# A change to a kernel

A Trainium2 kernel in raw Bass. Each change is traced through the code before it is run; then its result is given, and at the end why.

## The inputs

From the reference program:

~~~python
D_MODEL = 1024
BATCH = 1
SEQ = 256
DEPTH = 2
HEAD_DIM = 64
N_HEADS_A = 8
N_HEADS_B = 8
N_KV_B = 2
GQA_GROUP = N_HEADS_B // N_KV_B
DILATED_BRANCHES = ((128, 1), (512, 4), (2048, 16))
SWA_WINDOW = 128
BLK = 128
ROPE_THETA = 10000.0
D_FF = 3584
N_EXPERTS = 8
TOP_K = 2
RMS_EPS = 1e-5
WIDTH_A = N_HEADS_A * HEAD_DIM
WIDTH_B = N_HEADS_B * HEAD_DIM
KV_WIDTH_B = N_KV_B * HEAD_DIM
MIX_WIDTH = WIDTH_A + WIDTH_B
IN_SIZES = (WIDTH_A, WIDTH_A, WIDTH_A, WIDTH_B, KV_WIDTH_B, KV_WIDTH_B)
IN_WIDTH = sum(IN_SIZES)
IN_SPLITS = tuple(int(c) for c in np.cumsum(IN_SIZES)[:-1])
N_DENSE = (DEPTH + 1) // 2
N_MOE = DEPTH // 2
DEPTH_2 = 1
CTX_LEN = 256
GRID_W = 64
N_HEADS = 8
D_ATTN = N_HEADS * 2 * HEAD_DIM
D_HYENA = D_MODEL
SHORT_CONV = 3
FILTER_EMB = 33
FILTER_ORDER = 64
DECAY_TARGET = 1e-2
FAST_DECAY_PCT = 0.3
SLOW_DECAY_PCT = 1.5
D_FF_2 = 2816
Q_BLOCK = 128
N_MOD = 9
N_PROJ = 3 * D_HYENA + 3 * D_ATTN + 2 * D_MODEL
EPS = 1e-6
_drawn_inputs = setup_inputs
def setup_inputs(seed=0):
    out = dict(first_inputs(seed))
    for name, value in second_inputs(seed + 1).items():
        if name != "x":
            out[name + "_2"] = value
    return out
def setup_inputs(seed=0):
    import zlib
    import numpy as np
    out = dict(_drawn_inputs(seed))
    spreads = {}
    factors = {'mix_norm_a': 3.757,
     'mix_norm_b': 3.913,
     'sinks': 4.783,
     'ffn_norm': 3.191,
     'final_norm': 2.795,
     'b_ada_2': 3.733,
     'norm_g_2': 4.8,
     'hy_conv_b_2': 36.881,
     'filt_b1_2': 4.479,
     'filt_b2_2': 4.377,
     'filt_b3_2': 3.135,
     'filt_freq_2': 8.0,
     'lambda_k1_2': 24.632,
     'subln_g_2': 64.0,
     'lambda_q2_2': 3.835,
     'lambda_k2_2': 6.613}
    for name, (base, spread) in spreads.items():
        noise = np.random.default_rng([zlib.crc32(name.encode()), seed]).standard_normal(out[name].shape)
        drawn = base * np.exp(spread * noise) if base else spread * noise
        out[name] = jnp.asarray(drawn.astype(out[name].dtype))
    for name, factor in factors.items():
        out[name] = (out[name] * factor).astype(out[name].dtype)
    return out
~~~

## The kernel

This version passes the check below. Parts that the changes do not touch are left out, as marked.

~~~python
import math
from contextlib import ExitStack
import numpy as np
import concourse.bass as bass
from concourse import mybir
F32 = mybir.dt.float32
F32R = mybir.dt.float32r
I32 = mybir.dt.int32
U32 = mybir.dt.uint32
ALU = mybir.AluOpType
ACT = mybir.ActivationFunctionType
X = mybir.AxisListType.X
P = 128
SEQ = 256
D = 1024
KC = D // P
TILES = SEQ // P
HD = 64
# ... lines 19 to 23 left out
BW = 512
FB = 256
NB1 = FF // FB
NB2 = FF2 // FB
NADA = 9 * D // BW
SCALE = HD ** -0.5
# ... lines 30 to 36 left out
def shape_constants():
    L = SEQ
# ... lines 39 to 61 left out
    half = HD // 2
# ... lines 63 to 67 left out
    ss = np.stack([-s, s], 2).reshape(L, HD)
# ... lines 69 to 71 left out
    tt = t[:, None]
# ... lines 73 to 109 left out
def build(nc, t, out, AT1, N1, AT2, N2):
    ctx = ExitStack()
    with ctx:
        def sb(name, shape, dt=F32):
            return ctx.enter_context(nc.sbuf_tensor(name, shape, dt))
        def sem(name):
            return ctx.enter_context(nc.semaphore(name))
# ... lines 117 to 126 left out
        xn = sb("xn", [P, TILES, D])
# ... lines 128 to 133 left out
        gateG = sb("gateG", [P, 4, D])
        fnrow = sb("fnrow", [P, D])
# ... lines 136 to 146 left out
        ss = sb("ss", [P, 4])
        std = sb("std", [P, 4])
        rr = sb("rr", [P, 4])
# ... lines 150 to 163 left out
        with nc.sbuf_tensor("xs", [P, 2, KC, SEQ], F32R) as xs:
# ... lines 165 to 170 left out
        hds = sb("hds", [P, 2, 2, FB // P, P], F32R)
# ... lines 172 to 183 left out
        S = [ar(3584, 4, 384), ar(5120, 4, 384)]
# ... lines 185 to 196 left out
        def down_home(p, b):
            return by_rows(xs[:, 0, :, :] if p["name"] == "ff0x" else hTR[:, :, :]), by_rows(ringH[:, b % 2, :, :])
# ... lines 199 to 243 left out
        ps = ctx.enter_context(nc.psum_tensor("ps", [P, 8, 512], F32))
# ... lines 245 to 252 left out
        ident_in, consts_in, vecs_in, ctx_in, rows_in, pos_in = (sem(n) for n in ("ident_in", "consts_in", "vecs_in", "ctx_in", "rows_in", "pos_in"))
        x_in = [sem(f"x_in{tt}") for tt in range(TILES)]
        c2_in, w4_in, filt_in, rope2_in = (sem(n) for n in ("c2_in", "w4_in", "filt_in", "rope2_in"))
        A_full = [[sem(f"A_full{s}{h}") for h in range(2)] for s in range(2)]
        B_full = [sem(f"B_full{s}") for s in range(2)]
        A_lo_free = sem("A_lo_free")
        tile_done = sem("tile_done")
        vt_done, vt_copied, c_silu = sem("vt_done"), sem("vt_copied"), sem("c_silu")
        row_copied, spread, spread_copied, gain_in, pool_step, mods_ready = (sem(n) for n in ("row_copied", "spread", "spread_copied", "gain_in", "pool_step", "mods_ready"))
        act_step, dve_step = sem("act_step"), sem("dve_step")
        ang_ready, table_ready = sem("ang_ready"), sem("table_ready")
        x_ready, x_tile, eps_ready = sem("x_ready"), sem("x_tile"), sem("eps_ready")
        pn_std, pn_xn, pn_tp, pn_hi, pn_lo = (sem(n) for n in ("pn_std", "pn_xn", "pn_tp", "pn_hi", "pn_lo"))
        nrm_std, nrm_xn, nt_tp, nt_act, nt_dve = (sem(n) for n in ("nrm_std", "nrm_xn", "nt_tp", "nt_act", "nt_dve"))
        pj_act, pj_dve = sem("pj_act"), sem("pj_dve")
        silu_done, h_ready, tp_done, hdT_ready, down_done, acc_free = (sem(n) for n in ("silu_done", "h_ready", "tp_done", "hdT_ready", "down_done", "acc_free"))
        A_high, A_split = sem("A_high"), sem("A_split")
        B_high, B_low = sem("B_high"), sem("B_low")
        hd_high = sem("hd_high")
        xs_high, xs_split, xr_high, xr_split, xg_high, xg_split = (sem(n) for n in ("xs_high", "xs_split", "xr_high", "xr_split", "xg_high", "xg_split"))
        gcol_ready = sem("gcol_ready")
        rope_ready, qt_tp, qt_act, qt_dve = (sem(n) for n in ("rope_ready", "qt_tp", "qt_act", "qt_dve"))
        sc_done, nm_ready, e_ready, p_ready = (sem(n) for n in ("sc_done", "nm_ready", "e_ready", "p_ready"))
        pt_done, pt_act, pt_dve, pv_done, o_done = (sem(n) for n in ("pt_done", "pt_act", "pt_dve", "pv_done", "o_done"))
        rt_done, rt_ready, rt_exp = sem("rt_done"), sem("rt_ready"), sem("rt_exp")
        slot_mm, most_ready, col_ready, sel_ready, selg_ready = (sem(n) for n in ("slot_mm", "most_ready", "col_ready", "sel_ready", "selg_ready"))
        gathered, xg_ready, selg_tp, selgT_ready, mixed_back, added = (sem(n) for n in ("gathered", "xg_ready", "selg_tp", "selgT_ready", "mixed_back", "added"))
        f_mm, f_arg, f_sin, f_dec, f_h = (sem(n) for n in ("f_mm", "f_arg", "f_sin", "f_dec", "f_h"))
        k_mm, k_copied, rn_mm = sem("k_mm"), sem("k_copied"), sem("rn_mm")
        z_used, ut_tp, ut_copied, u_mm, y_ready, i_mm, i_used = (sem(n) for n in ("z_used", "ut_tp", "ut_copied", "u_mm", "y_ready", "i_mm", "i_used"))
        lam_ready, sl_sq, sl_std = sem("lam_ready"), sem("sl_sq"), sem("sl_std")
        s2_mm, s2_max, s2_exp, s2_p, s2_tp, s2_pt, s2_pv, s2_o = (sem(n) for n in ("s2_mm", "s2_max", "s2_exp", "s2_p", "s2_tp", "s2_pt", "s2_pv", "s2_o"))
        gates_open = sem("gates_open")
        y_mixed = sem("y_mixed")
# ... lines 287 to 293 stand in the diff
        A_LANDED, TILES_THROUGH, landed, through = [], [], [[0, 0], [0, 0]], 0
        SPLIT = {}
        def take(nb, loads, tiles):
            nonlocal a, through
            for _ in range(nb):
# ... lines 299 to 303 left out
        def proj(name, nb, tiles=2, by="both", split=False):
            nonlocal ja, jd, q
            ph[name] = dict(a=a, nb=nb, ja=ja, jd=jd, td=through, tiles=tiles, by=by, q=q, name=name)
            q += nb if split else 0
            take(nb, 1, tiles)
            ja += {"both": nb * tiles // 2, "act": nb * tiles}.get(by, 0)
            jd += {"both": nb * tiles // 2, "dve": nb * tiles}.get(by, 0)
        def ffn(name, nb, times=1, loads=2):
# ... lines 312 to 376 left out
        def pairs(eng, nb, first=0, straight=False):
# ... lines 378 to 390 left out
        def blocks(eng, nb, body, head=1):
# ... lines 392 to 404 left out
        def ffn_count(p, T, e, i, u, tt, back=0):
            return e * (2 * p["nb"]) + i * 4 + (2 * u + (tt + 1) * (2 // T) - 2 * back + p["s"])
        def thru(p, T, e, i, u, tt, back=0):
# ... lines 408 to 420 left out
            def done(self, ins):
                ins.then_inc(self.sm, 1)
                self.n += 1
                self.eng.wait_ge(self.sm, self.n)
        block = ctx.enter_context(nc.Block())
        @block.sync
        def _(sp):
# ... lines 428 to 448 left out
            def load_ffn(p, wg, wu, wd, e=0, ring=None, also=None):
                nb = p["nb"]
                vd = wd.rearrange("(k p) n -> p k n", p=P)
                def A(n, i, u):
                    a0 = p["a"] + u
                    for h in range(2):
                        if isinstance(i, int) and i == 0 and a0 - 2 not in SPLIT:
                            half_free(a0, h)
                        else:
                            sp.wait_ge(A_split, e * (2 * nb) + i * 4 + (2 * (p["q"] + u) - 3 + h))
                        sl = slice(4 * h, 4 * h + 4)
                        sp.dma_start(ringA[:, a0 % 2, sl, 0:FB], w2d(wg)[:, sl, bass.ds(n * FB, FB)]).then_inc(A_full[a0 % 2][h], 16)
                        sp.dma_start(ringA[:, a0 % 2, sl, FB:BW], w2d(wu)[:, sl, bass.ds(n * FB, FB)]).then_inc(A_full[a0 % 2][h], 16)
                def B(n, i, u):
                    b0 = p["b"] + u
                    v = e * nb + i * 2 + (b0 - 1)
                    if started(v):
                        sp.wait_ge(B_low, v)
# ... lines 467 to 490 left out
            def load_experts(p, wg, wu, wd):
                nb = p["nb"]
                def A(e, i, u):
                    a0 = p["a"] + u
                    for h in range(2):
                        if isinstance(e, int) and isinstance(i, int) and i == 0:
                            half_free(a0, h)
                        else:
                            sp.wait_ge(A_split, e * (2 * nb) + i * 4 + (2 * (p["q"] + u) - 3 + h))
                        sl = slice(4 * h, 4 * h + 4)
                        sp.dma_start(ringA[:, a0 % 2, sl, :], w2d((wg, wu)[u](e))[:, sl, bass.ds(i * BW, BW)]).then_inc(A_full[a0 % 2][h], 16)
                def B(e, i, u):
                    n, b0 = i * 2 + u, p["b"] + u
                    v = e * nb + i * 2 + (b0 - 1)
                    if started(v):
                        sp.wait_ge(B_low, v)
# ... lines 507 to 522 left out
            rows = [("attn_norm", 16), ("ffn_norm", 16), ("mix_norm_a", 8), ("mix_norm_b", 8), ("norm_g_2", 48),
# ... lines 524 to 537 left out
            for l in range(2):
                wi = t["w_in"][l * D:(l + 1) * D, :]
                p = ph[f"in{l}"]
                for n in range(5):
                    if l or n:
                        load_A(p["a"] + n, n, wi, FB if n == 4 else BW)
                    if l == 0 and n == 1:
                        sp.dma_start(fnrow[:, :], t["final_norm"].partition_broadcast(P)).then_inc(rows_in, 16)
# ... lines 546 to 567 left out
            for n, nm in enumerate(("filt_b1_2", "filt_b2_2", "filt_b3_2", "filt_freq_2")):
# ... lines 569 to 571 left out
            sp.dma_start(xn[0:64, :, :].rearrange("p a b -> p (a b)"), t["filt_w4_2"]).then_inc(w4_in, 16)
# ... lines 573 to 576 left out
            for n, nm in enumerate(("lambda_q1_2", "lambda_k1_2", "lambda_q2_2", "lambda_k2_2")):
# ... lines 578 to 581 left out
            load_proj(ph["q2"], t["w_in_2"], 3 * D)
            load_proj(ph["kv2"], t["w_in_2"], 4 * D)
            load_proj(ph["gt2"], t["w_in_2"], 6 * D)
            load_proj(ph["dao"], t["w_da_out_2"])
            load_proj(ph["wo"], t["w_o_2"])
# ... lines 587 to 595 stand in the diff
            tr = nc.tensor.transpose
            def idle_products(n):
                for _ in range(n):
                    mm(ps[:, 0, :], ident, c1[:, 0:BW], start=True, stop=True)
            def norm(c):
                for k in range(KC):
# ... lines 602 to 606 left out
                    for tt in range(TILES):
                        last = tr(ps[:, 2 + k % 2, tt * P:(tt + 1) * P], xn[:, tt, k * P:(k + 1) * P], ident)
# ... lines 609 to 612 left out
            def turn_rows(nm, tt, hf):
                p = PN[nm]
                pe.wait_ge(pn_xn, p["xn"] + (2 * hf + tt if p["mixed"] else tt) + 1)
# ... lines 616 to 620 left out
            def project_split(p, nm, after):
                nb, T = p["nb"], p["tiles"]
# ... lines 623 to 625 left out
                for n in range(nb):
                    a0 = p["a"] + n
                    cols = FB if nb % 2 and n == nb - 1 else BW
                    for tt in range(T):
                        if n >= 2:
                            pe.wait_ge(*emptied(p, n // 2 - 1, n % 2, tt))
                        for h in range(2):
# ... lines 633 to 642 left out
                            if h == 0:
                                after(n, tt)
                        m.then_inc(tile_done, 1)
            def project(p, lhs, bank=lambda u, tt: 4 + 2 * u + tt, last_cols=BW, between=None):
                nb, T = p["nb"], p["tiles"]
# ... lines 648 to 650 left out
                for n, i, u in pairs(pe, nb, straight=not p["ja"]):
                    a0 = p["a"] + u
                    cols = last_cols if nb % 2 and isinstance(n, int) and n == nb - 1 else BW
                    for tt in range(T):
                        if not (isinstance(n, int) and n < 2):
                            pe.wait_ge(*emptied(p, i - 1, u, tt))
                        for k in range(KC):
                            if tt == 0 and k % 4 == 0:
                                pe.wait_ge(A_full[a0 % 2][k // 4], i * 16 + A_LANDED[a0])
                            m = mm(ps[:, bank(u, tt), 0:cols], lhs(tt, k), ringA[:, a0 % 2, k, 0:cols], start=k == 0, stop=k == KC - 1)
                            if tt == T - 1 and k == 3:
                                m.then_inc(A_lo_free, 1)
# ... lines 663 to 669 stand in the diff
                        for h in range(2):
                            if tt == 0:
                                pe.wait_ge(A_split, 2 * p["q"] + h + 1)
                            rows_split(rows, tt, h)
                            for k in range(4 * h, 4 * h + 4):
                                for n, (l, r) in enumerate(((0, 0), (0, 1), (1, 0))):
                                    m = mm(ps[:, tt, :], lhs(l, tt, k), As[:, h, r, k % 4, :], start=k == 0 and n == 0, stop=k == KC - 1 and n == 2)
                            if h == 1:
                                m.then_inc(tile_done, 1)
                            elif tt == 0:
                                for hf in range(2):
                                    turn_rows(rows, 1, hf)
                            else:
                                m.then_inc(A_lo_free, 1)
                def gu(i, u, h):
                    a_ = e * (2 * nb) + i * 4 + (2 * (p["q"] + u) + h + 1)
                    for tt in range(T):
# ... lines 687 to 691 left out
                        if tt == 0:
                            pe.wait_ge(A_split, a_)
                            if isinstance(i, int) and i == 0 and u == 0:
                                pe.wait_ge(xsm, ready + h)
                        for k in range(4 * h, 4 * h + 4):
                            for n, (l, r) in enumerate(((0, 0), (0, 1), (1, 0))):
                                m = mm(ps[:, bank, :], lhs(l, tt, k), As[:, h, r, k % 4, :], start=k == 0 and n == 0, stop=k == KC - 1 and n == 2)
                        if h == 1:
                            m.then_inc(tile_done, 2 // T)
                    if h == 0:
                        m.then_inc(A_lo_free, 1)
                def turn(i, u):
                    for tt in range(T):
                        pe.wait_ge(h_ready, ffn_count(p, T, e, i, u, tt))
                        v = ffn_count(p, T, e, i, u, tt, 1)
                        if started(v):
                            pe.wait_ge(hdT_ready, v)
# ... lines 709 to 714 stand in the diff
                        buf = tt if T == 2 else u
                        if first and tt == 0 and (p["f"] or not isinstance(e, int)):
                            pe.wait_ge(acc_free, e + p["f"])
                        pe.wait_ge(hdT_ready, ffn_count(p, T, e, i, u, tt))
                        if tt == 0:
                            pe.wait_ge(B_low, e * nb + i * 2 + (p["b"] + u + 1))
                        for q in range(2):
                            for n, (l, r) in enumerate(((0, 0), (0, 1), (1, 0))):
                                for half in range(2):
                                    w = Bs[:, q, r, :] if weights is None else weights[r][:, q, :]
                                    m = mm(ps[:, 4 + 2 * tt + half, :], hds[:, buf, l, q, :], w[:, half * 512:(half + 1) * 512],
                                           start=first and q == 0 and n == 0, stop=q == 1 and n == 2, skip_group_check=True)
                        m.then_inc(down_done, 2 // T)
                def body(i, u, last):
                    lead = leads and isinstance(i, int) and i == 0 and u == 0
                    prev = (i, 0) if u else (i - 1, 1)
                    if lead and rows:
# ... lines 732 to 734 left out
                    if turns_free and isinstance(i, int):
                        turns_free(2 * i + u)
                    if not lead:
                        turn(*prev)
                    gu(i, u, 1)
                    if last and drains:
# ... lines 741 to 747 stand in the diff
                        after(2 * i + u)
                blocks(pe, nb, body, head)
            moe = ph["moe"]
            def gate_or_up(e, i, u, h, T, lhs, ready, rows_split_):
                for tt in range(T):
                    bank = u if T == 1 else 2 * u + tt
                    if h == 0:
                        full, half = ffn_count(moe, 2, e, i - 1, 1, 1), ffn_count(moe, 2, e, i, 0, tt, 1)
                        if T == 2 and u == 0 and started(half):
                            pe.wait_ge(hdT_ready, half)
                        if started(full):
                            pe.wait_ge(h_ready if u else silu_done, full)
                    if tt == 0:
                        pe.wait_ge(A_split, e * (2 * NB1) + i * 4 + (2 * (moe["q"] + u) + h + 1))
                        if isinstance(i, int) and i == 0 and u == 0:
                            pe.wait_ge(rows_split_, ready + h)
                    for k in range(4 * h, 4 * h + 4):
                        for n, (l, r) in enumerate(((0, 0), (0, 1), (1, 0))):
                            m = mm(ps[:, bank, :], lhs(l, tt, k), As[:, h, r, k % 4, :], start=k == 0 and n == 0, stop=k == KC - 1 and n == 2)
                    if h == 1:
                        m.then_inc(tile_done, 2 // T)
                if h == 0:
                    m.then_inc(A_lo_free, 1)
            def turn_part(e, i, u, T, bank=2, follows=True):
                for tt in range(T):
                    pe.wait_ge(h_ready, ffn_count(moe, T, e, i, 1, tt))
                    v = ffn_count(moe, T, e, i, u, tt, 1)
                    if follows and started(v):
                        pe.wait_ge(hdT_ready, v)
# ... lines 777 to 780 left out
            def down_part(e, i, u, T, weights=None, qs=range(2)):
                first = isinstance(i, int) and i == 0 and u == 0
                for tt in range(T):
                    if first and tt == 0:
                        pe.wait_ge(acc_free, e + moe["f"])
                    pe.wait_ge(hdT_ready, ffn_count(moe, T, e, i, u, tt))
                    if tt == 0:
                        pe.wait_ge(B_low, e * NB1 + i * 2 + (moe["b"] + u + 1))
# ... lines 789 to 793 left out
                    if 1 in qs:
                        m.then_inc(down_done, 2 // T)
# ... lines 796 to 827 left out
            def expert(e):
                first, final = isinstance(e, int) and e == 0, isinstance(e, int) and e == NE - 1
                def after(n):
# ... lines 831 to 858 left out
            def spread_row(n, bank=1):
# ... lines 860 to 868 left out
                else:
                    for q, (g, who) in enumerate(GATE_OF[m]):
                        pe.wait_ge(spread_copied, units_before(n) + q)
                        mm(ps[:, bank, :], k1("pick")[:, who * P:(who + 1) * P], arow[:, n % 2, :], start=True, stop=True).then_inc(spread, 1)
# ... lines 873 to 886 left out
            def heads(l):
                def head(h):
# ... lines 889 to 892 left out
                def turn_heads(c):
# ... lines 894 to 897 left out
                    for tt in range(TILES):
                        rows = qkv[:, tt, c * P:(c + 1) * P] if c < 8 else qkv[:, tt, 1536 + (c - 8) * P:1536 + (c - 7) * P] if c < 12 else kdup[:, tt, (c - 12) * P:(c - 11) * P]
# ... lines 900 to 975 left out
            split_stream = lambda l, tt, k: xs[:, l, k, tt * P:(tt + 1) * P]
# ... lines 977 to 1168 left out
            def project_late(p, first, lhs):
                for n in range(p["nb"]):
                    G = first + n
                    for h in range(2):
# ... lines 1173 to 1175 left out
                        for tt in range(TILES):
# ... lines 1177 to 1179 left out
                            if h:
                                m.then_inc(tile_done, 1)
# ... lines 1182 to 1209 left out
            def gates_part(n):
# ... lines 1211 to 1217 left out
                if half:
                    m.then_inc(tile_done, 1)
# ... lines 1220 to 1251 left out
            for n in range(2):
                for h in range(2):
                    weights_split(p, n, h)
                    for tt in range(TILES):
# ... lines 1256 to 1258 left out
                        if h:
                            m.then_inc(tile_done, 1)
# ... lines 1261 to 1266 left out
            for n, h, tt in ((0, 0, 0), (0, 0, 1), (0, 1, 0), (1, 0, 0), (1, 1, 0), (0, 1, 1), (1, 0, 1), (1, 1, 1)):
# ... lines 1268 to 1274 left out
                if h:
                    m.then_inc(tile_done, 1)
                elif tt == TILES - 1:
                    m.then_inc(A_lo_free, 1)
                if n == 0 and h == 0 and tt == 0:
                    pe.wait_ge(y_mixed, 4)
# ... lines 1281 to 1287 stand in the diff
            ch = Chain(pool, pool_step)
            pool.wait_ge(vt_copied, 1)
            pool.wait_ge(spread_copied, units_before(16))
            for m, j in COL_OF.items():
                last = G.tensor_tensor(modT[:, j, :, :], modT[:, j, :, :], vcol[:, 2, 8 * m:8 * m + 8].unsqueeze(2).broadcast_to([P, KC, 2]), ALU.add)
# ... lines 1293 to 1301 left out
            for w, (gain, bias, rows_, fac) in enumerate(((1, 2, (0, 1), 0.5), (3, 5, (2,), 1.0), (5, 8, (3,), 0.5))):
                pool.dma_start(vec_row, t["b_ada_2"][bias * D:(bias + 1) * D].partition_broadcast(P)).then_inc(gain_in, 16)
# ... lines 1304 to 1314 left out
        def _(act):
            A = nc.scalar.activation
            ch = Chain(act, act_step)
            def squares(src, nparts, eps, dst=None):
# ... lines 1319 to 1323 left out
                A(std[:, 0:2 * nparts], ss[:, 0:2 * nparts], ACT.Sqrt, bias=epsc[eps], scale=1.0 / n).then_inc(nrm_std, 1)
            epsc = {1e-5: small[:, 500:501], 1e-6: small[:, 501:502]}
            def norm(c, wait, src, scale, bias=None, dst=None, nparts=1, eps=1e-5, parts=False):
# ... lines 1327 to 1336 left out
            def chunks(c, scale, bias, dst, parts=False):
                for k in range(0, KC, 2):
                    act.wait_ge(nt_tp, 8 * c + k + 1)
                    kw = {} if bias is None else dict(bias=bias(k))
                    A(dst[:, k, :], ps[:, 2 + k % 2, 0:SEQ], ACT.Copy if bias is None else ACT.Identity, scale=scale(k), **kw).then_inc(nt_act, 1)
# ... lines 1342 to 1352 left out
            def tile_root(j0, j1, n, eps=1e-5):
                A(std[:, j0:j1], ss[:, j0:j1], ACT.Sqrt, bias=epsc[eps], scale=1.0 / n).then_inc(pn_std, 1)
# ... lines 1355 to 1362 left out
            def late_high(p, n, h):
                a0 = p["a"] + n
                if not (p["name"] == "wo" and n == 1):
                    act.wait_ge(*((tile_done, TILES_THROUGH[a0 - 1]) if h else (A_lo_free, a0)))
# ... lines 1367 to 1372 left out
            def copy_out(p, dst, func=ACT.Copy, last_cols=BW, bank=lambda u, tt: 4 + 2 * u + tt, straight=True):
                nb, T = p["nb"], p["tiles"]
                for n, i, u in pairs(act, nb, straight=straight):
                    cols = last_cols if nb % 2 and isinstance(n, int) and n == nb - 1 else BW
                    for tt in range(0, T, 2 if p["by"] == "both" else 1):
                        act.wait_ge(tile_done, i * (2 * T) + (u * T + tt + 1 + p["td"]))
                        A(dst(tt, n, cols), ps[:, bank(u, tt), 0:cols], func).then_inc(pj_act, 1)
            def A_parts(p, e, i, u, h, fresh=False):
# ... lines 1381 to 1385 left out
                else:
                    act.wait_ge(tile_done, e * (2 * p["nb"]) + i * 4 + TILES_THROUGH[p["a"] + u - 1])
# ... lines 1388 to 1396 left out
            def feed(p, T, e=0, ahead=False, head=1, leads=True, drains=True, before=None, within=None, split_rows=None):
                nb = p["nb"]
                def hidden(i, u):
                    for tt in range(T):
                        act.wait_ge(tp_done, ffn_count(p, T, e, i, u, tt))
                        v = ffn_count(p, T, e, i, u, tt, 1)
                        if started(v):
                            act.wait_ge(down_done, v)
                        A(hds[:, tt if T == 2 else u, 0, :, :].rearrange("p a b -> p (a b)"), ps[:, 2 + tt, 0:FB], ACT.Copy).then_inc(hd_high, 2 // T)
                def body(i, u, last):
                    if before and isinstance(i, int):
                        before(2 * i + u)
                    if not (leads and isinstance(i, int) and i == 0 and u == 0):
                        hidden(*((i, 0) if u else (i - 1, 1)))
                    if within and isinstance(i, int):
                        within(2 * i + u)
                    nxt = (i + 1, 0) if u else (i, 1)
                    if not last or ahead:
                        A_parts(p, e, *nxt, 0)
                    if last and split_rows:
                        split_rows(0)
                    b0 = p["b"] + u
                    if last and drains:
                        act.wait_ge(B_full[b0 % 2], e * (8 * nb) + i * 16 + 16 * (b0 // 2 + 1))
                        A(down_home(p, b0)[0], ringB[:, b0 % 2, :, :], ACT.Copy).then_inc(B_high, 1)
                    for tt in range(T):
                        act.wait_ge(tile_done, thru(p, T, e, i, u, tt))
                        v = ffn_count(p, T, e, i, u, tt, 3 - T)
                        if started(v):
                            act.wait_ge(h_ready, v)
                        A(sg[:, tt if T == 2 else u, :], ps[:, tt if T == 2 else u, 0:FB], ACT.Silu).then_inc(silu_done, 2 // T)
                    if not last or ahead:
                        A_parts(p, e, *nxt, 1)
                    if last and split_rows:
                        split_rows(1)
                    if last and drains:
                        hidden(i, u)
                        return
                    act.wait_ge(B_full[b0 % 2], e * (8 * nb) + i * 16 + 16 * (b0 // 2 + 1))
                    v = ffn_count(p, 2, e, i, u, 1, 1)
                    if started(v):
                        act.wait_ge(down_done, v)
                    A(Bs[:, :, 0, :], ringB[:, b0 % 2, :, :], ACT.Copy).then_inc(B_high, 1)
                blocks(act, nb, body, head)
# ... lines 1441 to 1567 left out
                    act.wait_ge(tile_done, p["td"])
# ... lines 1569 to 1590 left out
                    act.wait_ge(tile_done, p["td"] + 2 * n + 1)
# ... lines 1592 to 1710 left out
            def x_rows(n):
# ... lines 1712 to 1714 left out
                if n in (2, 3):
                    tt = n - 2
                    scale, shift = mod_cols(0, 0)
# ... lines 1718 to 1742 left out
            def context_out(q):
                n, tt = q // 2, q % 2
                act.wait_ge(tile_done, ph["kvc"]["td"] + q + 1)
                A((Vc if n < 2 else Kc)[:, tt, (n % 2) * BW:(n % 2 + 1) * BW], ps[:, tt, :], ACT.Copy).then_inc(pj_act, 1)
# ... lines 1747 to 1749 left out
            def filter_decay(tt):
                if tt:
                    act.wait_ge(f_h, tt)
                A(decay, k2("absdelta"), ACT.Exp, scale=k2("negt")[:, tt:tt + 1]).then_inc(f_dec, 1)
# ... lines 1754 to 1770 left out
            act.wait_ge(B_low, ph["ff0x"]["b"] + NB2)
# ... lines 1772 to 1783 left out
            for n in range(6):
# ... lines 1785 to 1788 left out
                for c in range(4 * n, 4 * n + 4):
                    act.wait_ge(tile_done, ph["z"]["td"] + c + 1)
                    if c >= 18:
                        act.wait_ge(z_used, c - 1)
                    A(z_dst(c), ps[:, (c + 4) % 8, 0:SEQ], ACT.Identity, scale=taps(1, c), bias=vcol[:, 1, 72 + c:73 + c]).then_inc(z_first, 1)
                late_high(*nxt, 1)
            u_rows(1)
            def linear_part(c):
                if c >= 4:
                    act.wait_ge(i_used, c - 3)
                A(i_tmp(c), uT[:, c, :], ACT.Copy, scale=vcol[:, 0, 112 + c:113 + c]).then_inc(i_lin, 1)
# ... lines 1800 to 1806 left out
            for nm, n in LATE[6:14]:
# ... lines 1808 to 1810 left out
                act.wait_ge(tile_done, p["td"] + 2 * n + 1)
# ... lines 1812 to 1818 left out
            def weigh(n):
# ... lines 1820 to 1822 left out
                for m in range(2):
                    last = A(E2[:, n % 2, m, :], ps[:, 4 + 2 * (n % 2) + m, :], ACT.Exp, bias=small[:, 400 + 2 * (n % 2) + m:401 + 2 * (n % 2) + m],
                             scale=SCALE, accum_out=small[:, 404 + 2 * (n % 2) + m:405 + 2 * (n % 2) + m])
# ... lines 1826 to 1832 left out
            for n in range(16):
# ... lines 1834 to 1843 left out
                if n % 2:
                    tile, p = n // 2, ph["gt2"]
                    act.wait_ge(tile_done, p["td"] + tile + 1)
                    b, tt = tile // 2, tile % 2
                    A((SGh if b < 2 else SGd)[:, tt, (b % 2) * BW:(b % 2 + 1) * BW], ps[:, 1 + 2 * tt, :], ACT.Copy).then_inc(pj_act, 1)
            nc.scalar.preload_act_table(ACT.Sqrt)
            ch.done(head_square(15))
            A(small[:, 432:448], small[:, 416:432], ACT.Sqrt, scale=1.0 / P, bias=epsc[1e-6]).then_inc(sl_std, 1)
# ... lines 1852 to 1856 left out
            for hf in range(2):
                out_high(0, hf, scale=small[:, 257:258])
# ... lines 1859 to 1866 left out
            out_high(4, 0)
            late_high(p, 0, 1)
            out_high(4, 1)
            late_high(p, 1, 0)
            late_high(p, 1, 1)
# ... lines 1872 to 1882 stand in the diff
                sl = slice(tt * P, (tt + 1) * P)
                act.wait_ge(pn_tp, PN["ff1"]["tp"] + 2 * tt + 2)
                for j in range(4):
                    last = A(hT[:, 4 + j, sl], ps[:, 2 * tt + 1, j * P:(j + 1) * P], ACT.Identity, scale=scale(4 + j), bias=shift(4 + j))
                ch.done(last)
                act.wait_ge(pn_plain, tt + 1)
# ... lines 1889 to 1891 left out
            A_parts(ph["ff1"], 0, 0, 0, 0, fresh=True)
            mixed_root(0)
            mixed_first(1)
            tile_stats("ff1", 0, x, [(x_mixed, 1)])
# ... lines 1896 to 1898 left out
            A_parts(ph["ff1"], 0, 0, 0, 1, fresh=True)
            tile_stats("ff1", 1, x, [(x_mixed, 2)])
            tile_root(1, 2, D, 1e-6)
            split_rows(1)
            nc.scalar.preload_act_table(ACT.Silu)
# ... lines 1904 to 1912 stand in the diff
            ch = Chain(dve, dve_step)
            def wait(*pairs_):
                for sm, v in pairs_:
                    dve.wait_ge(sm, v)
            def norm(c, name, src, scale, dst, bias=None, nparts=1, parts=None):
                scaled(name, src, nparts)
                chunks(c, scale, dst, bias, parts)
            def scaled(name, src, nparts=1):
                n = D // nparts
                dve.wait_ge(nrm_std, SQ[name])
                ch.done(V.reciprocal(rr[:, 0:2 * nparts], std[:, 0:2 * nparts]))
                for tt in range(TILES):
                    for q in range(nparts):
                        j = tt * nparts + q
                        last = V.tensor_scalar(xn[:, tt, q * n:(q + 1) * n], src[:, tt, q * n:(q + 1) * n], rr[:, j:j + 1], None, ALU.mult)
                last.then_inc(nrm_xn, 1)
            def chunks(c, scale, dst, bias=None, parts=None):
                for k in range(1, KC, 2):
                    dve.wait_ge(nt_tp, 8 * c + k + 1)
                    if bias is None:
                        V.tensor_scalar(dst[:, k, :], ps[:, 3, 0:SEQ], scale(k), None, ALU.mult).then_inc(nt_dve, 1)
                    else:
                        V.tensor_scalar(dst[:, k, :], ps[:, 3, 0:SEQ], scale(k), bias(k), ALU.mult, ALU.add).then_inc(nt_dve, 1)
# ... lines 1936 to 1940 left out
            def tile_scale(nm, tt, src, nth, sl=slice(0, D), j=None):
                p = PN[nm]
                j = tt if j is None else j
                dve.wait_ge(pn_std, p["std"] + nth)
                ch.done(V.reciprocal(rr[:, j:j + 1], std[:, j:j + 1]))
                V.tensor_scalar(tokens(nm)[:, tt, sl], src[:, tt, sl], rr[:, j:j + 1], None, ALU.mult).then_inc(pn_xn, 1)
# ... lines 1947 to 1967 left out
            def copy_out(p, dst, last_cols=BW, bank=lambda u, tt: 4 + 2 * u + tt):
                nb, T = p["nb"], p["tiles"]
                for n, i, u in pairs(dve, nb, straight=True):
                    cols = last_cols if nb % 2 and n == nb - 1 else BW
                    for tt in range(1, T, 2):
                        dve.wait_ge(tile_done, n * T + tt + 1 + p["td"])
                        V.tensor_copy(dst(tt, n, cols), ps[:, bank(u, tt), 0:cols]).then_inc(pj_dve, 1)
            def add_out(p, n, tt):
                dve.wait_ge(tile_done, 2 * n + tt + 1 + p["td"])
# ... lines 1977 to 1991 left out
            def feed(p, T, e=0, ahead=False, head=1, leads=True, drains=True, after=None, within=None, split_rows=None, settles=True):
                nb = p["nb"]
                def hidden(i, u):
                    for tt in range(T):
                        buf = tt if T == 2 else u
                        dve.wait_ge(hd_high, ffn_count(p, T, e, i, u, tt))
                        flat = lambda v: v.rearrange("p a b -> p (a b)")
                        V.tensor_tensor(flat(hds[:, buf, 1, :, :]), ps[:, 2 + tt, 0:FB], f32(flat(hds[:, buf, 0, :, :])), ALU.subtract).then_inc(hdT_ready, 2 // T)
                def body(i, u, last):
                    if not (leads and isinstance(i, int) and i == 0 and u == 0):
                        hidden(*((i, 0) if u else (i - 1, 1)))
                    if within and isinstance(i, int):
                        within(2 * i + u)
                    nxt = (i + 1, 0) if u else (i, 1)
                    if not last or ahead:
                        A_parts(p, e, *nxt, 0)
                    if last and split_rows:
                        split_rows(0)
                    if last and drains:
                        dve.wait_ge(B_high, e * nb + i * 2 + (p["b"] + u + 1))
                        hi, lo = down_home(p, p["b"] + u)
                        V.tensor_tensor(lo, ringB[:, (p["b"] + u) % 2, :, :], f32(hi), ALU.subtract).then_inc(B_low, 1)
                    for tt in range(T):
                        buf = tt if T == 2 else u
                        dve.wait_ge(silu_done, ffn_count(p, T, e, i, u, tt))
                        v = ffn_count(p, T, e, i, u, tt, 3 - T)
                        if started(v):
                            dve.wait_ge(tp_done, v)
                        V.tensor_tensor(hh[:, buf, :], sg[:, buf, :], ps[:, buf, FB:BW], ALU.mult).then_inc(h_ready, 2 // T)
                    if not last or ahead:
                        A_parts(p, e, *nxt, 1)
                    if last and split_rows:
                        split_rows(1)
                    if last and drains:
                        hidden(i, u)
                    else:
                        dve.wait_ge(B_high, e * nb + i * 2 + (p["b"] + u + 1))
                        V.tensor_tensor(Bs[:, :, 1, :], ringB[:, (p["b"] + u) % 2, :, :], f32(Bs[:, :, 0, :]), ALU.subtract).then_inc(B_low, 1)
                    if after and isinstance(i, int):
                        after(2 * i + u)
                blocks(dve, nb, body, head)
                if drains and settles:
                    dve.wait_ge(down_done, e * (2 * nb) + (p["s"] + 2 * nb))
            def unit_low(e, i, u, h):
                A_parts(ph["moe"], e, i, u, h)
            def part_low(e, i, u, T, bank=2):
                flat = lambda v: v.rearrange("p a b -> p (a b)")
                for tt in range(T):
                    buf = u if T == 1 else tt
                    dve.wait_ge(hd_high, ffn_count(ph["moe"], T, e, i, u, tt))
# ... lines 2042 to 2057 left out
            def acc(tt):
                return ps[:, 4 + 2 * tt:6 + 2 * tt, :].rearrange("p a b -> p (a b)")
# ... lines 2060 to 2084 left out
            def expert(e):
                first, final = isinstance(e, int) and e == 0, isinstance(e, int) and e == NE - 1
                def after(n):
# ... lines 2088 to 2199 left out
            for l in range(2):
# ... lines 2201 to 2230 left out
                    dve.wait_ge(tile_done, p["td"] + 2 * n + 2)
# ... lines 2232 to 2266 left out
                def weights(g):
# ... lines 2268 to 2439 left out
                        last = V.tensor_scalar(hT[:, 4 + j, tt * P:(tt + 1) * P], ps[:, 3, j * P:(j + 1) * P], m["scale"](4 + j), m["bias"](4 + j), ALU.mult, ALU.add)
# ... lines 2441 to 2551 left out
            for nm, n in LATE[6:14]:
# ... lines 2553 to 2555 left out
                dve.wait_ge(tile_done, p["td"] + 2 * n + 2)
# ... lines 2557 to 2622 left out
            def mix(n, tt):
                p, c = ph["dao"], slice(n * BW, (n + 1) * BW)
                dve.wait_ge(tile_done, p["td"] + 2 * n + tt + 1)
# ... lines 2626 to 2640 left out
            out_low(4, 0)
            mix(1, 0)
            mix(1, 1)
            weight_low(p, 0, 1)
            out_low(4, 1)
# ... lines 2646 to 2660 stand in the diff
                dve.wait_ge(pn_tp, PN["ff1"]["tp"] + 2 * tt + 1)
                for j in range(4):
                    last = V.tensor_scalar(hT[:, j, tt * P:(tt + 1) * P], ps[:, 2 * tt, j * P:(j + 1) * P], cols["scale"](j), cols["bias"](j), ALU.mult, ALU.add)
                last.then_inc(pn_plain, 1)
            def split_rows(tt):
                for hf in range(2):
                    dve.wait_ge(pn_hi, PN["ff1"]["hi"] + 2 * tt + hf + 1)
# ... lines 2668 to 2690 stand in the diff
    "router": (D, NE), "moe_w_gate": (NE, D, FF), "moe_w_up": (NE, D, FF), "moe_w_down": (NE, FF, D), "final_norm": (D,),
    "c_2": (D,), "ctx_2": (SEQ, D), "c_ctx_2": (D,), "w_ada_2": (D, 9 * D), "b_ada_2": (-1,), "norm_g_2": (-1,),
    "w_ff_in_2": (2 * D, 2 * FF2), "w_ff_out_2": (2 * FF2, D), "w_in_2": (D, 8 * D), "hy_conv_w_2": (-1,), "hy_conv_b_2": (-1,),
    "filt_w1_2": (33, 64), "filt_b1_2": (64,), "filt_w2_2": (64, 64), "filt_b2_2": (64,), "filt_w3_2": (64, 64), "filt_b3_2": (64,),
    "filt_w4_2": (64, 2 * D), "filt_freq_2": (64,), "hy_bias_2": (-1,), "lambda_q1_2": (64,), "lambda_k1_2": (64,),
# ... lines 2696 to 2709 left out
~~~

## The check

Each version is built for the chip and then run in the instruction-level simulator with its race detector on. The run must end, and the outputs must be finite and agree with the reference within bounds. A version can fail by a data race, a semaphore race, a deadlock, NaN or inf, wrong values, a read of memory that it has not written, or a refusal by the build. The simulator fills memory that was never written with NaN and refuses most reads of bytes that still belong to an earlier tile.

## Change 1, to the kernel above

~~~diff
--- before.py
+++ after.py
@@ -287,7 +287,7 @@
         y_high = sem("y_high")
         xh_high, xh_low, z_first, i_lin, u_high, u_split = (sem(n) for n in ("xh_high", "xh_low", "z_first", "i_lin", "u_high", "u_split"))
         o_scaled, ot_tp, ot_hi, ot_lo = (sem(n) for n in ("o_scaled", "ot_tp", "ot_hi", "ot_lo"))
-        wo_std, x_mixed, pn_plain, fin_std, x_out = (sem(n) for n in ("wo_std", "x_mixed", "pn_plain", "fin_std", "x_out"))
+        wo_std, x_mixed, pn_plain, fin_std, x_out, gated, acc_half, squared = (sem(n) for n in ("wo_std", "x_mixed", "pn_plain", "fin_std", "x_out", "gated", "acc_half", "squared"))
         out_done = sem("out_done")
         a, b, s, f, ja, jd, q, xc = 0, 0, 0, 0, 0, 0, 0, 0
         ph = {}
@@ -587,9 +587,11 @@
             last = TILES_THROUGH[ph["ff1"]["a"] - 1]
             load_ffn(ph["ff1"], t["w_ff_in_2"][D:2 * D, 0:FF2], t["w_ff_in_2"][D:2 * D, FF2:2 * FF2], t["w_ff_out_2"][FF2:2 * FF2, :], ring=(tile_done, last))
             for tt in range(TILES):
-                sp.wait_ge(x_out, tt + 1)
-                sp.dma_start(out[tt * P:(tt + 1) * P, :], x[:, tt, :]).then_inc(out_done, 16)
-            sp.wait_ge(out_done, 32)
+                for half in range(2):
+                    c = slice(half * BW, (half + 1) * BW)
+                    sp.wait_ge(x_out, 2 * tt + half + 1)
+                    sp.dma_start(out[tt * P:(tt + 1) * P, c], x[:, tt, c]).then_inc(out_done, 16)
+            sp.wait_ge(out_done, 64)
         @block.tensor
         def _(pe):
             mm = nc.tensor.matmul
@@ -663,7 +665,7 @@
                         m.then_inc(tile_done, 1)
                     if between and n == 0:
                         between()
-            def feed(p, lhs, T, e=0, ready=None, xsm=None, after=None, head=1, leads=True, drains=True, rows=None, turns_free=None):
+            def feed(p, lhs, T, e=0, ready=None, xsm=None, after=None, head=1, leads=True, drains=True, rows=None, turns_free=None, halves=False):
                 nb = p["nb"]
                 def gu_rows():
                     for tt in range(T):
@@ -709,6 +711,17 @@
                         for q in range(2):
                             m = tr(ps[:, 2 + tt, q * P:(q + 1) * P], hh[:, tt if T == 2 else u, q * P:(q + 1) * P], ident)
                         m.then_inc(tp_done, 2 // T)
+                def down_halves(i, u, weights):
+                    for tt in range(T):
+                        pe.wait_ge(hdT_ready, ffn_count(p, T, e, i, u, tt))
+                        if tt == 0:
+                            pe.wait_ge(B_low, e * nb + i * 2 + (p["b"] + u + 1))
+                        for half in range(2):
+                            for q in range(2):
+                                for n, (l, r) in enumerate(((0, 0), (0, 1), (1, 0))):
+                                    m = mm(ps[:, 4 + 2 * tt + half, :], hds[:, tt, l, q, :], weights[r][:, q, half * 512:(half + 1) * 512],
+                                           start=False, stop=q == 1 and n == 2, skip_group_check=True)
+                            m.then_inc(down_done if half else acc_half, 1)
                 def down(i, u, tts=range(T), weights=None):
                     first = isinstance(i, int) and i == 0 and u == 0
                     for tt in tts:
@@ -741,7 +754,7 @@
                         down(*prev, tts=(0,))
                         turn(i, u)
                         down(*prev, tts=(1,))
-                        down(i, u, weights=down_home(p, p["b"] + u))
+                        (down_halves if halves else down)(i, u, weights=down_home(p, p["b"] + u))
                     elif not lead:
                         down(*prev)
                     if after and isinstance(i, int):
@@ -1281,7 +1294,7 @@
                     turn_out(YH, 4, 1)
             for hf in range(2):
                 turn_rows("ff1", 0, hf)
-            feed(ph["ff1"], split_stream, 2, rows="ff1")
+            feed(ph["ff1"], split_stream, 2, rows="ff1", halves=True)
         @block.gpsimd
         def _(pool):
             G = nc.gpsimd
@@ -1872,11 +1885,13 @@
             nc.scalar.preload_act_table(ACT.Sqrt)
             def mixed_first(tt):
                 act.wait_ge(tile_done, p["td"] + 2 * tt + 1)
-                ch.done(A(fnrow[:, 0:BW], ps[:, 4 + tt, :], ACT.Square, accum_out=ss[:, tt:tt + 1]))
+                A(fnrow[:, 0:BW], ps[:, 4 + tt, :], ACT.Square, accum_out=ss[:, tt:tt + 1]).then_inc(squared, 1)
+                act.wait_ge(squared, 2 * tt + 1)
                 ch.done(A(std[:, 2 + tt:3 + tt], ss[:, tt:tt + 1], ACT.Identity, scale=1.0 / D, bias=epsc[1e-6]))
             def mixed_root(tt):
                 act.wait_ge(tile_done, p["td"] + 2 * tt + 2)
-                ch.done(A(fnrow[:, 0:BW], ps[:, 6 + tt, :], ACT.Square, accum_out=ss[:, 2 + tt:3 + tt]))
+                A(fnrow[:, 0:BW], ps[:, 6 + tt, :], ACT.Square, accum_out=ss[:, 2 + tt:3 + tt]).then_inc(squared, 1)
+                act.wait_ge(squared, 2 * tt + 2)
                 A(std[:, tt:tt + 1], ss[:, 2 + tt:3 + tt], ACT.Sqrt, bias=std[:, 2 + tt:3 + tt], scale=1.0 / D).then_inc(wo_std, 1)
             scale, shift = mod_cols(2, 0)
             def split_rows(tt):
@@ -1904,9 +1919,14 @@
             feed(ph["ff1"], 2)
             nc.scalar.preload_act_table(ACT.Sqrt)
             for tt in range(TILES):
+                act.wait_ge(acc_half, tt + 1)
+                A(fnrow[:, 0:BW], ps[:, 4 + 2 * tt, :], ACT.Square, accum_out=ss[:, tt:tt + 1]).then_inc(squared, 1)
+                act.wait_ge(squared, 2 * TILES + 2 * tt + 1)
+                ch.done(A(std[:, 2 + tt:3 + tt], ss[:, tt:tt + 1], ACT.Identity, scale=1.0 / D, bias=epsc[1e-6]))
                 act.wait_ge(down_done, ph["ff1"]["s"] + 2 * NB2 - 1 + tt)
-                ch.done(A(xn[:, tt, :], ps[:, 4 + 2 * tt:6 + 2 * tt, :].rearrange("p a b -> p (a b)"), ACT.Square, accum_out=ss[:, tt:tt + 1]))
-                A(std[:, tt:tt + 1], ss[:, tt:tt + 1], ACT.Sqrt, bias=epsc[1e-6], scale=1.0 / D).then_inc(fin_std, 1)
+                A(fnrow[:, 0:BW], ps[:, 5 + 2 * tt, :], ACT.Square, accum_out=ss[:, 2 + tt:3 + tt]).then_inc(squared, 1)
+                act.wait_ge(squared, 2 * TILES + 2 * tt + 2)
+                A(std[:, tt:tt + 1], ss[:, 2 + tt:3 + tt], ACT.Sqrt, bias=std[:, 2 + tt:3 + tt], scale=1.0 / D).then_inc(fin_std, 1)
         @block.vector
         def _(dve):
             V = nc.vector
@@ -2646,15 +2666,15 @@
             for h in range(2):
                 weight_low(p, 1, h)
             A_parts(ph["ff1"], 0, 0, 0, 0)
-            def mixed_out(tt):
+            def mixed_gate(tt, n):
+                c = slice(n * BW, (n + 1) * BW)
+                dve.wait_ge(squared, 2 * tt + n + 1)
+                V.tensor_tensor(xn[:, tt, c], ps[:, 4 + 2 * n + tt, :], gateG[:, 2, c], ALU.mult).then_inc(gated, 1)
+            def mixed_add(tt):
                 dve.wait_ge(wo_std, tt + 1)
                 ch.done(V.reciprocal(rr[:, 2 + tt:3 + tt], std[:, tt:tt + 1]))
-                for n in range(2):
-                    c = slice(n * BW, (n + 1) * BW)
-                    last = V.scalar_tensor_tensor(xn[:, tt, c], ps[:, 4 + 2 * n + tt, :], rr[:, 2 + tt:3 + tt], gateG[:, 2, c], ALU.mult, ALU.mult)
-                ch.done(last)
-            def mixed_add(tt):
-                V.tensor_tensor(x[:, tt, :], x[:, tt, :], xn[:, tt, :], ALU.add).then_inc(x_mixed, 1)
+                dve.wait_ge(gated, 2 * tt + 2)
+                V.scalar_tensor_tensor(x[:, tt, :], xn[:, tt, :], rr[:, 2 + tt:3 + tt], x[:, tt, :], ALU.mult, ALU.add).then_inc(x_mixed, 1)
                 dve.wait_ge(x_mixed, tt + 1)
             cols = mod_cols(2, 0)
             def plain_rows(tt):
@@ -2668,23 +2688,31 @@
                     part = (slice(None), slice(4 * hf, 4 * hf + 4), slice(tt * P, (tt + 1) * P))
                     V.tensor_tensor(xs[:, 1, 4 * hf:4 * hf + 4, tt * P:(tt + 1) * P], hT[part], f32(xs[:, 0, 4 * hf:4 * hf + 4, tt * P:(tt + 1) * P]), ALU.subtract).then_inc(pn_lo, 1)
             wait((mods_ready, 4))
-            mixed_out(0)
+            for n in range(2):
+                mixed_gate(0, n)
             mixed_add(0)
+            mixed_gate(1, 0)
             tile_scale("ff1", 0, x, 1)
             plain_rows(0)
-            mixed_out(1)
+            mixed_gate(1, 1)
+            mixed_add(1)
             split_rows(0)
-            mixed_add(1)
             A_parts(ph["ff1"], 0, 0, 0, 1)
             tile_scale("ff1", 1, x, 2)
             plain_rows(1)
             split_rows(1)
             feed(ph["ff1"], 2, settles=False)
             for tt in range(TILES):
+                for half in range(2):
+                    c = slice(half * BW, (half + 1) * BW)
+                    dve.wait_ge(squared, 2 * TILES + 2 * tt + half + 1)
+                    V.tensor_tensor(xn[:, tt, c], ps[:, 4 + 2 * tt + half, :], gateG[:, 3, c], ALU.mult).then_inc(gated, 1)
                 dve.wait_ge(fin_std, tt + 1)
                 ch.done(V.reciprocal(rr[:, tt:tt + 1], std[:, tt:tt + 1]))
-                ch.done(V.scalar_tensor_tensor(xn[:, tt, :], acc(tt), rr[:, tt:tt + 1], gateG[:, 3, :], ALU.mult, ALU.mult))
-                V.tensor_tensor(x[:, tt, :], x[:, tt, :], xn[:, tt, :], ALU.add).then_inc(x_out, 1)
+                for half in range(2):
+                    c = slice(half * BW, (half + 1) * BW)
+                    dve.wait_ge(gated, 2 * TILES + 2 * tt + half + 1)
+                    V.scalar_tensor_tensor(x[:, tt, c], xn[:, tt, c], rr[:, tt:tt + 1], x[:, tt, c], ALU.mult, ALU.add).then_inc(x_out, 1)
 LAYOUT = {
     "x": (SEQ, D), "positions": (SEQ,), "attn_norm": (-1,), "w_in": (2 * D, QKV), "mix_norm_a": (-1,), "mix_norm_b": (-1,),
     "sinks": (-1,), "w_out": (2 * D, D), "ffn_norm": (-1,), "dense_w_gate": (D, FF), "dense_w_up": (D, FF), "dense_w_down": (FF, D),
~~~

### Trace

1. Hunks in order.
- Semaphores: `gated`, `acc_half` and `squared` are added.
- sync: the output goes out as four half-row DMAs. They wait `x_out` 1..4, and the last wait is `out_done` 64.
- PE: `down_halves` replaces the last `down` of ff1. It writes banks 4..7, bank by bank, and increments `acc_half` and `down_done`.
- ACT, mixed stage: the squares increment `squared`.
- ACT, final stage: two half squares go into `fnrow`, with `ss` and `std` columns 0..3.
- DVE, mixed stage: `mixed_gate` writes `xn` and `mixed_add` combines into `x`. The calls are reordered.
- DVE, final stage: the same split by halves, with `gateG[:, 3]`.

2. Semaphore budget. The printed declarations, counted by name and expanded for rings, come to roughly 140 with the three new ones. The Trainium skill's overview gives 256 on the core, of which some are reserved, and the printed names stay below that.

3. PE counts in `down_halves`. T is 2.
- tt=0: half 0 runs q=0,1 with three products each into bank 4, and its last matmul gives `acc_half`=1. Half 1 does the same into bank 5 and gives `down_done` +1.
- tt=1: banks 6 and 7, `acc_half`=2, `down_done` +1.
- The total per unit is 2, as `2 // T` per tt gave before. ACT's wait `s + 2*NB2 - 1 + tt` is therefore met by half 1 of tile tt.
- Does dropping `start=first` lose a start? This unit is the drained last one, after `down(*prev, ...)`, so `first` was false and `start=False` is the same.
- The operands match the old ones: `hds[:, tt, l, q, :]` has buf = tt, and `weights[r][:, q, half*512:...]` is the same slice in one index.
- Could bank 4 still miss products at `acc_half` 1? The `down(*prev, tts=(0,))` call precedes it. The TensorE page states that matmuls complete in program order, so the increment covers them.

4. PSUM banks in the final stage.
- ACT reads bank 4 after `acc_half` 1 while PE writes bank 5, then 6 and 7. These are different banks.
- DVE reads bank 4 after `squared` 5, when ACT's square of bank 4 has completed. ACT's next read is bank 5, after `down_done`.
- DVE reads bank 5 only after `squared` 6, and ACT is then on bank 6.
- tt=1: bank 6 is read by ACT after `acc_half` 2 and by DVE after `squared` 7. Bank 7 follows after 8.
- No bank has two engines at once, which is what the PSUM page requires.

5. Values of `squared`.
- Mixed stage: first(0)=1, root(0)=2, first(1)=3, root(1)=4. The calls of `mixed_first(0)` and `mixed_root(1)` are in left-out lines. The printed order `mixed_root(0)`, `mixed_first(1)` and the formulas `2*tt+1` and `2*tt+2` fit only this order.
- Final stage with TILES=2: 5, 6, 7, 8.
- ACT waits for each value before the next increment, so the increments cannot be confused. DVE asks 1, 2, 3, 4, then 5..8.

6. Values of `gated`. The gates give (0,0)=1 and (0,1)=2, and `mixed_add(0)` waits 2. Then (1,0)=3 and (1,1)=4, and `mixed_add(1)` waits 4. In the final stage tt=0 gives 5 and 6 and waits 5 and 6; tt=1 gives 7 and 8 and waits 7 and 8. Each same-engine read of `xn` has its semaphore, which the VectorE page says the DRAIN does not replace. `rr` is covered by `ch.done`.

7. Mixed-stage banks. PE order is (n,h,tt) = 000, 001, 010, 100, 110, 011, 101, 111, so `tile_done` +1 closes bank 4, +2 bank 6, +3 bank 5, +4 bank 7. `mixed_gate(0,0)` reads bank 4 at `squared` 1, when PE has no write to bank 4 left. `mixed_gate(0,1)` reads bank 6 at 2, (1,0) bank 5 at 3, (1,1) bank 7 at 4. In each case ACT's square of that bank is finished.
- Can ff1's first `down` overwrite banks 4..7 too early? It needs `hdT_ready`, which DVE gives after `mixed_add(1)` waited `gated` 4 and `x_mixed` 2. That orders the reads first.

8. Deadlock from the reorder. `mixed_gate(1, 0)` now stands before `tile_scale("ff1", 0, x, 1)` and needs ACT's `mixed_first(1)`.
- ACT issues that after `mixed_root(0)` and before `tile_stats("ff1", 0, ...)`. It waits only `tile_done` +3, from PE's wo loop. That loop precedes the ff1 row turns and needs no `pn_xn`, and DVE's `weight_low` calls are already issued.
- `mixed_add(1)` before `split_rows(0)` needs `wo_std` 2. The old `mixed_out(1)` in that region needed the same value. No cycle arises.

9. `xn` overwritten earlier than before. `mixed_gate(0,0)` writes `xn[:,0,0:512]` at `tile_done` +1, and (1,0) writes `xn[:,1,0:512]` at +3.
- Would PE still read them? `turn_out` of YH runs before those counts, and the printed `xn` is a tensor of its own. The buffer of wo's second split weights is in left-out lines, and nothing printed places it in `xn`.
- `turn_rows("ff1", 0, ...)` may read tile 0 of the token rows while DVE writes tile 1 of `xn`; these slices are disjoint. `tile_scale` for tile 1 comes after `x_mixed` 2, when the gated rows have been read.

10. Scratch in `fnrow`, `ss` and `std`. Every square into `fnrow` in the mixed and final stages is followed by a `squared` wait, so these writes are ordered.
- In the final stage `ss[:, tt]` gives `std[:, 2+tt]` = ss/D + eps, closed by `ch.done`. Then `ss[:, 2+tt]` gives sqrt(ss/D + that). This equals the full-row root with eps added once.
- DVE reads `std[:,0]` after `fin_std` 1 while ACT writes columns 3 and 1, so no overlap.
- `final_norm` in `fnrow` is already overwritten by the mixed stage, so nothing later needs it.

11. Arithmetic and legality. The old form was (ps·r)·g, then + x. The new form is (ps·g)·r + x, which differs only in rounding. Each gate has one PSUM input and one SBUF input. The combine has two SBUF inputs starting at partition 0, with in-place `x` at equal positions.

12. Output. `x_out` reaches 1, 2, 3, 4 in DVE order, and the DMA waits `2*tt+half+1` match. DVE's next write goes to the other half of `x`, disjoint from the DMA's read. Four DMAs give 64, and the only wait on `out_done` is the full sum, which no partial mix of completions can reach.

13. Weighing. No printed line leaves a fault. The riskiest new access is DVE's read of bank 4 while PE is still finishing the same tile's bank 5. It is closed by `dve.wait_ge(squared, 2 * TILES + 2 * tt + half + 1)` behind ACT's `acc_half` wait. What remains is the left-out aliasing around `xn`. The forecast is that this version passes.

Verdict before the run: it passes the check (chance of passing: 90 in 100).

### Result

The version passed the check. It also gave the right result on a Trainium2 chip.

## Why change 1 passed

A near version failed with a data race:

~~~text
PsumBankConflict: PSUM bank conflict (core 0): Activation READ(ps) and the earlier DVE READ(ps) both use PSUM bank 6, partitions 0-31, and nothing orders them: the earlier instruction is DVE instruction #1673 and engine Activation is only synchronized with DVE instructions through #1670.
Prior Instruction I-15579 : DVE TensorTensor wait:S[tile_done]>=404 out=[dt.float32@xn_set+512:[[2048, 128], [1, 512]]] in=[dt.float32@ps_set+3072:[[4096, 128], [1, 512]], dt.float32@gateG_set+2560:[[4096, 128], [1, 512]]] op=AluOpType.mult  update:S[gated]++1
[cut]
~~~

From that version to this one (the hunks that bear on the fault; one other is left out):

~~~diff
--- before.py
+++ after.py
@@ -1886,9 +1886,11 @@
             def mixed_first(tt):
                 act.wait_ge(tile_done, p["td"] + 2 * tt + 1)
-                ch.done(A(fnrow[:, 0:BW], ps[:, 4 + tt, :], ACT.Square, accum_out=ss[:, tt:tt + 1]))
+                A(fnrow[:, 0:BW], ps[:, 4 + tt, :], ACT.Square, accum_out=ss[:, tt:tt + 1]).then_inc(squared, 1)
+                act.wait_ge(squared, 2 * tt + 1)
                 ch.done(A(std[:, 2 + tt:3 + tt], ss[:, tt:tt + 1], ACT.Identity, scale=1.0 / D, bias=epsc[1e-6]))
             def mixed_root(tt):
                 act.wait_ge(tile_done, p["td"] + 2 * tt + 2)
-                ch.done(A(fnrow[:, 0:BW], ps[:, 6 + tt, :], ACT.Square, accum_out=ss[:, 2 + tt:3 + tt]))
+                A(fnrow[:, 0:BW], ps[:, 6 + tt, :], ACT.Square, accum_out=ss[:, 2 + tt:3 + tt]).then_inc(squared, 1)
+                act.wait_ge(squared, 2 * tt + 2)
                 A(std[:, tt:tt + 1], ss[:, 2 + tt:3 + tt], ACT.Sqrt, bias=std[:, 2 + tt:3 + tt], scale=1.0 / D).then_inc(wo_std, 1)
             scale, shift = mod_cols(2, 0)
@@ -1919,8 +1921,10 @@
             for tt in range(TILES):
                 act.wait_ge(acc_half, tt + 1)
-                ch.done(A(fnrow[:, 0:BW], ps[:, 4 + 2 * tt, :], ACT.Square, accum_out=ss[:, tt:tt + 1]))
+                A(fnrow[:, 0:BW], ps[:, 4 + 2 * tt, :], ACT.Square, accum_out=ss[:, tt:tt + 1]).then_inc(squared, 1)
+                act.wait_ge(squared, 2 * TILES + 2 * tt + 1)
                 ch.done(A(std[:, 2 + tt:3 + tt], ss[:, tt:tt + 1], ACT.Identity, scale=1.0 / D, bias=epsc[1e-6]))
                 act.wait_ge(down_done, ph["ff1"]["s"] + 2 * NB2 - 1 + tt)
-                ch.done(A(fnrow[:, 0:BW], ps[:, 5 + 2 * tt, :], ACT.Square, accum_out=ss[:, 2 + tt:3 + tt]))
+                A(fnrow[:, 0:BW], ps[:, 5 + 2 * tt, :], ACT.Square, accum_out=ss[:, 2 + tt:3 + tt]).then_inc(squared, 1)
+                act.wait_ge(squared, 2 * TILES + 2 * tt + 2)
                 A(std[:, tt:tt + 1], ss[:, 2 + tt:3 + tt], ACT.Sqrt, bias=std[:, 2 + tt:3 + tt], scale=1.0 / D).then_inc(fin_std, 1)
         @block.vector
@@ -2665,5 +2669,5 @@
             def mixed_gate(tt, n):
                 c = slice(n * BW, (n + 1) * BW)
-                dve.wait_ge(tile_done, p["td"] + 2 * tt + n + 1)
+                dve.wait_ge(squared, 2 * tt + n + 1)
                 V.tensor_tensor(xn[:, tt, c], ps[:, 4 + 2 * n + tt, :], gateG[:, 2, c], ALU.mult).then_inc(gated, 1)
             def mixed_add(tt):
@@ -2702,8 +2706,5 @@
                 for half in range(2):
                     c = slice(half * BW, (half + 1) * BW)
-                    if half:
-                        dve.wait_ge(down_done, ph["ff1"]["s"] + 2 * NB2 - 1 + tt)
-                    else:
-                        dve.wait_ge(acc_half, tt + 1)
+                    dve.wait_ge(squared, 2 * TILES + 2 * tt + half + 1)
                     V.tensor_tensor(xn[:, tt, c], ps[:, 4 + 2 * tt + half, :], gateG[:, 3, c], ALU.mult).then_inc(gated, 1)
                 dve.wait_ge(fin_std, tt + 1)
~~~

The place most easily broken is where ACT and DVE both read one wo or ff1 PSUM bank, ACT for the square and DVE for the gate product. `mixed_gate` waits `squared` at `2 * tt + n + 1`. That increment is attached to ACT's `Square` on bank `4 + 2 * n + tt`, so DVE reads only after ACT has finished.

The near version waited `tile_done` on both sides. Its message names a DVE `TensorTensor` behind `S[tile_done]>=404`, with `ps` offset 3072 = 6 × 512 (bank 6), `xn` offset 512 and `gateG` offset 2560 = 2 × 1024 + 512. That is `mixed_gate(0, 1)`. The Activation side is cut; it is likely the `Square` in `mixed_root(0)`, which reads `ps[:, 6 + tt, :]`. PE's increment released both readers and ordered neither against the other.

In the final stage the near version had the same shape: both engines waited `acc_half` or `down_done`. Now `squared` 5 to 8 order them. That near fault was not reported, since the message stops at the first.

The deciding rule stands on the Trainium skill's PSUM page and in the message: two engines may not use one bank and quadrant at the same time, two reads included.

The trace in hindsight. The forecast was right. Steps 4 and 7 decided it: DVE reads each bank only once ACT's square of it has completed, and step 5 fixes the values 1 to 8 that make this hold.

Step 9 is false where it says "writes `xn[:,0,0:512]` at `tile_done` +1, and (1,0) writes `xn[:,1,0:512]` at +3": the code waits `squared` 1 and 3, each raised by an ACT square after that `tile_done` count.

Step 5 placed `mixed_first(0)` and `mixed_root(1)` in left-out lines, and step 9 left the aliasing around `xn` open. The pass settles both for this version in the simulator.

To carry over. When a fused read of a PSUM bank is split so that a second engine can start on the same bank, check that the second reader waits on the first reader's own completion, and not only on the matmul's increment that releases both.
